# A change to a kernel

A Trainium2 kernel in raw Bass. Each change is traced through the code before it is run; then its result is given, and at the end why.

## The inputs

From the reference program:

~~~python
D_MODEL = 1024
BATCH = 1
SEQ = 1024
DEPTH = 1
DEC_BATCH = 8
DEC_SEQ = 1
PAST_LEN = 2048
PAGE_SIZE = 128
FFN_DIM = 2816
RWKV_HEADS = 8
RWKV_HEAD = 64
RWKV_DIM = RWKV_HEADS * RWKV_HEAD
DECAY_LORA = 64
ICLR_LORA = 64
GATE_LORA = 128
RWKV_PROJ = 3 * RWKV_DIM + DECAY_LORA + ICLR_LORA + GATE_LORA
LNX_EPS = 64e-5
MLA_HEADS = 8
QK_NOPE = 64
QK_ROPE = 32
V_HEAD = 64
Q_LORA = 768
KV_LORA = 256
CACHE_W = KV_LORA + QK_ROPE
MLA_SCALE = (QK_NOPE + QK_ROPE) ** -0.5
ROPE_BASE = 10000.0
Q_BLOCK = 128
MEM_TOKENS = 256
MEM_HEADS = 4
MEM_HEAD_DIM = 128
MEM_DIM = MEM_HEADS * MEM_HEAD_DIM
N_BRANCH = 3
IN_PROJ = RWKV_PROJ + Q_LORA + KV_LORA + QK_ROPE + MEM_DIM + N_BRANCH * D_MODEL
IN_SPLITS = (RWKV_PROJ,
             RWKV_PROJ + Q_LORA,
             RWKV_PROJ + Q_LORA + KV_LORA,
             RWKV_PROJ + Q_LORA + KV_LORA + QK_ROPE,
             RWKV_PROJ + Q_LORA + KV_LORA + QK_ROPE + MEM_DIM)
RMS_EPS = 1e-6
PAGE_POOL_SPARE = 4
~~~

The reference program's inputs, by name, type and shape:

~~~text
x_prompt: float32 [1, 1024, 1024]
x_sample: float32 [8, 1, 1024]
cache_mla: float32 [1, 160, 128, 288]
state_rwkv: float32 [1, 8, 8, 64, 64]
state_shift: float32 [1, 8, 1792]
cache_mem_k: float32 [1, 8, 256, 4, 128]
cache_mem_v: float32 [1, 8, 256, 4, 128]
page_table: int32 [8, 16]
mem_prompt: float32 [1, 256, 1024]
ffn1_pre: float32 [1, 1024]
ffn1_post: float32 [1, 1024]
ffn1_gate: float32 [1, 1024, 2816]
ffn1_up: float32 [1, 1024, 2816]
ffn1_down: float32 [1, 2816, 1024]
mix_pre: float32 [1, 1024]
mix_post: float32 [1, 1024]
w_in: float32 [1, 1024, 6432]
rwkv_mu: float32 [1, 1792]
rwkv_w0: float32 [1, 512]
rwkv_w2: float32 [1, 64, 512]
rwkv_a0: float32 [1, 512]
rwkv_a2: float32 [1, 64, 512]
rwkv_g2: float32 [1, 128, 512]
rwkv_k_k: float32 [1, 512]
rwkv_k_a: float32 [1, 512]
rwkv_r_k: float32 [1, 8, 64]
rwkv_lnx_g: float32 [1, 512]
rwkv_lnx_b: float32 [1, 512]
rwkv_w_o: float32 [1, 512, 1024]
mla_q_norm: float32 [1, 768]
mla_w_qb: float32 [1, 768, 768]
mla_kv_norm: float32 [1, 256]
mla_w_uk: float32 [1, 256, 8, 64]
mla_w_uv: float32 [1, 256, 8, 64]
mla_w_o: float32 [1, 512, 1024]
mem_norm: float32 [1, 1024]
mem_w_k: float32 [1, 1024, 512]
mem_w_v: float32 [1, 1024, 512]
mem_w_o: float32 [1, 512, 1024]
w_out: float32 [1, 1024, 1024]
ffn2_pre: float32 [1, 1024]
ffn2_post: float32 [1, 1024]
ffn2_gate: float32 [1, 1024, 2816]
ffn2_up: float32 [1, 1024, 2816]
ffn2_down: float32 [1, 2816, 1024]
~~~

## The kernel

This version passes the check below. Parts that the changes do not touch are left out, as marked.

~~~python
import numpy as np
import concourse.bass as bass
from concourse import mybir
from contextlib import ExitStack
F32 = mybir.dt.float32
ALU = mybir.AluOpType
ACT = mybir.ActivationFunctionType
AX = mybir.AxisListType
P = 128
D = 1024
DT = D // P
SEQ = 1024
DEC = 8
T = SEQ + DEC
# ... lines 15 to 19 left out
class Count:
    def __init__(self, k, name):
        self.sem = k.nc.alloc_semaphore(name=name)
        k.semaphores.append(self.sem)
        self.n = 0
    def up(self, instruction, by=1):
        instruction.then_inc(self.sem, by)
        self.n += by
        return self.n
# ... lines 29 to 32 left out
        before, k.semaphores = k.semaphores, []
# ... lines 34 to 61 left out
    bank = [k.ps[s][:, :].rearrange("p (f t) -> p f t", f=4) for s in range(4)]
# ... lines 63 to 113 left out
def store_y(k, src):
# ... lines 115 to 120 left out
    bank = [k.ps[s][:, :].rearrange("p (f t) -> p f t", f=4) for s in range(4)]
    copied = Count(k, "y_lhs_copied")
    lhs = k.C[:, 0:2, 0:D].rearrange("p s (f t) -> p s f t", f=DT)
    with nc.Block() as block:
        @block.scalar
        def _(act):
            with act.Fori(0, n_tiles // 2) as pair:
                i = pair * 2
                for s in range(2):
                    act.wait_ge(transposed.sem, 2 * i + 2 * s + 2)
                    nc.scalar.activation(lhs[:, s], src[:, :, bass.ds((i + s) * P, P)], ACT.Copy).then_inc(copied.sem, 1)
# ... lines 132 to 181 left out
class InverseRms:
# ... lines 183 to 187 left out
        self.sums = k.ps[7][:, 0:n // 2 * 16].rearrange("p (i j) -> p j i", j=16)
        self.full = cols // P
        self.factor = k.psum_flat[:, 0:cols]
        self.act_s = Steps(k, name + "_squares", [("sq", f) for f in range(n)] + ["root"])
        self.dve_s = Steps(k, name + "_pairs", [("pair", i) for i in range(n // 2)] + ["sum", "inverse"])
        self.pe_s = Steps(k, name + "_sums", list(range(n // 2)) + ["spread"])
        self.chain = Count(k, name + "_inverse_chain")
    def columns(self, op):
        ins = op(self.k.rms_col[:, 0:self.full], self.sums[:, 0:self.full, :])
# ... lines 197 to 209 left out
    def on_dve(self, dve):
        for i in range(self.n // 2):
            a, b = self.slots[i % 2]
            self.act_s.wait(dve, ("sq", 2 * i + 1))
# ... lines 214 to 217 left out
        ins = self.columns(lambda out, x: self.k.nc.vector.reciprocal(out, out))
# ... lines 219 to 238 left out
def rms_norm(k, name, src, n, gain, dst=None, residual=None, half=1.0, cols=T, to_src=False, fetch=None):
# ... lines 240 to 246 left out
    with nc.Block() as block:
# ... lines 248 to 257 left out
        def add(eng, f):
# ... lines 259 to 281 left out
def project(k, name, x, kt, w_dram, col0, n, out):
# ... lines 283 to 288 left out
    def load(sp, s, i):
        sp.dma_start(w[:, s], src[:, :, bass.ds(col0 + i * P, P)]).then_inc(landed[s].sem, 16)
# ... lines 291 to 325 left out
        self.sem = k.nc.alloc_semaphore(name=name)
        k.semaphores.append(self.sem)
        self.steps, self.per, self.primed, self.at = list(steps), len(steps), primed, 0
# ... lines 329 to 334 left out
    def wait(self, eng, step, it=0, before=0):
        n = self.steps.index(step) + 1 + self.per * (int(self.primed) - before)
        eng.wait_ge(self.sem, it * self.per + n)
RH, RN = 8, 64
RD = RH * RN
RT = RD // P
RPROJ = 3 * RD + 64 + 64 + 128
RPT = RPROJ // P
CH = 64
# ... lines 344 to 357 left out
        self.banks = (6, 7, 0)
# ... lines 359 to 376 left out
def rwkv_vectors(k):
# ... lines 378 to 385 left out
    pe_s = Steps(k, "vec_products", [(m, j) for j in J for m in "za"] + ["sums"] + [("spread", j) for j in J])
    norms = HeadNorms(k)
    act_s = Steps(k, "vec_functions", ["tanh", "gate"] + [(m, j) for j in J for m in "sa"] +
                  ["root"] + [(m, j) for j in J for m in ("up", "down", "prev")])
    dve_s = Steps(k, "vec_elementwise", [(m, j) for j in J for m in ("sq",)] + ["inverse"] +
                  [("kn", j) for j in J] + [(m, j) for j in J for m in ("cum", "scaled")])
# ... lines 392 to 397 left out
    with nc.Block() as block:
# ... lines 399 to 404 left out
        def _(pe):
# ... lines 406 to 421 left out
            for j in J:
                dve_s.wait(pe, ("sq", j))
# ... lines 424 to 431 left out
        def _(act):
            act_s.done(nc.scalar.activation(low[0:64], low[0:64], ACT.Tanh), "tanh")
            act_s.done(nc.scalar.activation(gl, gl, ACT.Sigmoid), "gate")
            for j in J:
                pe_s.wait(act, ("z", j))
                for g in G:
                    ins = nc.scalar.activation(s_[:, j, grp(g)], k.ps[g][:, 0:TG], ACT.Sigmoid,
                                               bias=k.w0[:, j:j + 1])
                act_s.done(ins, ("s", j))
                pe_s.wait(act, ("a", j))
                for g in G:
                    ins = nc.scalar.activation(a_[:, j, grp(g)], k.ps[3 + g][:, 0:TG], ACT.Sigmoid,
                                               bias=k.a0[:, j:j + 1])
                act_s.done(ins, ("a", j))
            pe_s.wait(act, "sums")
# ... lines 447 to 453 left out
        def _(dve):
            def link(ins):
                chain.up(ins)
                dve.wait_ge(chain.sem, chain.n)
# ... lines 458 to 460 left out
                dve_s.done(nc.vector.tensor_tensor(k.A[:, 4 + j], kn[:, j], kn[:, j], ALU.mult), ("sq", j))
# ... lines 462 to 464 left out
            for j in J:
                pe_s.wait(dve, ("spread", j))
                norm = k.A[:, 4 + j]
                at = 512 * 3 * (j % 2)
# ... lines 469 to 491 left out
def rwkv_scan(k):
# ... lines 493 to 506 left out
    X = k.rw
# ... lines 508 to 519 left out
    bank = [[k.ps[4 * s + b][:, :] for b in range(4)] for s in R2]
    def half(b, lo, c):
        return b[:, lo:lo + RT * c].rearrange("p (h c) -> p h c", h=RT)
    pe_s = Steps(k, "scan_products",
                 [(m, s) for s in R2 for m in ("gram", "turned")] +
                 [(m, s, l) for l in LV for m in ("Y", "Z") for s in R2][:-1] +
                 [("W", 0), ("Z", 1, LV[-1]), ("U", 0), ("S", 0), ("W", 1), ("U", 1), ("O", 0), ("S", 1), ("O", 1)],
                 primed=True)
    act_s = Steps(k, "scan_copies",
                  [("turned", s) for s in R2] + [("Y", s, l) for l in LV for s in R2] +
                  [(m, s) for s in R2 for m in "WU"] + [("O", s) for s in R2], primed=True)
    dve_s = Steps(k, "scan_masks_and_sums",
                  [("gram", s) for s in R2] + [("first", s) for s in R2] +
                  [("T", s, l) for l in LV for s in R2] + [("state", s) for s in R2], primed=True)
# ... lines 534 to 538 left out
    with nc.Block() as block:
        @block.gpsimd
        def _(pool):
            nc.gpsimd.memset(ST[0][:, :, :], 0.0).then_inc(zeroed.sem, 1)
            with pool.Fori(0, NCH // 2) as it:
                for s in R2:
                    pe_s.wait(pool, ("O", s), it, before=1)
                    dve_s.wait(pool, ("state", s), it, before=1)
                    at = bass.ds((it * 2 + s) * CH, CH)
# ... lines 548 to 562 left out
        def _(pe):
            pe_s.prime(pe)
            pe.wait_ge(zeroed.sem, 1)
            def settled():
                pe.sem_inc(settled_at.sem, 1)
# ... lines 568 to 688 left out
        def _(dve):
            dve_s.prime(dve)
            with dve.Fori(0, NCH // 2) as it:
# ... lines 692 to 699 left out
                for s in R2:
# ... lines 701 to 703 left out
                    nc.vector.tensor_tensor(Tm[s], Tm[s], k.ident4, ALU.add).then_inc(chain.sem, 1)
# ... lines 705 to 717 left out
                for s in R2:
                    pe_s.wait(dve, ("S", s), it)
# ... lines 720 to 727 left out
def rwkv_sample_step(k):
# ... lines 729 to 731 left out
    W = k.W[:, :, :].rearrange("p s c -> p (s c)")
    S = W[:, 0:2048].rearrange("p (i j) -> p i j", j=RN)
# ... lines 734 to 757 left out
    with nc.Block() as block:
        @block.sync
        def _(sp):
            sp.dma_start(S, state).then_inc(state_landed.sem, 16)
# ... lines 762 to 773 left out
            sp.dma_start(state_out, S).then_inc(stored.sem, 16)
# ... lines 775 to 812 left out
        def _(dve):
            def link(ins):
                chain.up(ins)
                dve.wait_ge(chain.sem, chain.n)
# ... lines 817 to 828 left out
            nc.vector.tensor_tensor(S, S, tmp, ALU.add).then_inc(stepped.sem, 1)
            dve.wait_ge(stepped.sem, 1)
            link(nc.vector.tensor_tensor(tmp, S, over_rows(0), ALU.mult))
            nc.vector.tensor_reduce(o, tmp, AX.X, ALU.add).then_inc(stepped.sem, 1)
@stage
def rwkv_finish(k):
# ... lines 835 to 838 left out
    pe_s = Steps(k, "fin_sums", [x for j in range(RT + 1) for x in
                 ([("mean", j), ("bonus", j)] if j < RT else []) + ([("var", j - 1)] if j else [])] +
                 ["sums"] + [(m, j) for j in J for m in ("spread", "g")])
    act_s = Steps(k, "fin_functions", [("sq", j) for j in J] + ["root"] + [("g", j) for j in J])
    dve_s = Steps(k, "fin_elementwise", [x for j in J for x in [("rk", j), ("centred", j), ("bonus", j)]] + ["inverse"] +
                  [("norm", j) for j in J])
# ... lines 845 to 849 left out
    with nc.Block() as block:
# ... lines 851 to 854 left out
        def _(pe):
            pe.wait_ge(landed.sem, 16)
            for j in range(RT + 1):
# ... lines 858 to 870 left out
                if j:
                    act_s.wait(pe, ("sq", j - 1))
# ... lines 873 to 887 left out
        def _(act):
# ... lines 889 to 891 left out
            pe_s.wait(act, "sums")
            act_s.done(norms.each(lambda c, x: nc.scalar.activation(c, x, ACT.Sqrt, scale=1.0 / RN,
                                                                    bias=k.lnx_eps[0:2 * RT, 0:1])), "root")
# ... lines 895 to 900 left out
        def _(dve):
            def link(ins):
                chain.up(ins)
                dve.wait_ge(chain.sem, chain.n)
# ... lines 905 to 970 left out
def ffn_core(k, name, w_gate, w_up, w_down):
# ... lines 972 to 982 left out
    pe_s = Steps(k, name + "_products", gu_steps + dn_steps, primed=True)
# ... lines 984 to 986 left out
    act_s = Steps(k, name + "_functions", steps_of(("sig", "hi")), primed=True)
    dve_s = Steps(k, name + "_sums", steps_of(("silu", "h", "lo")) + dn_steps, primed=True)
# ... lines 989 to 994 left out
    def load(sp, u, i):
# ... lines 996 to 1000 left out
        for m in range(2):
            sp.dma_start(raw[u][:, m * D:(m + 1) * D].rearrange("p (f c) -> p f c", f=DT),
                         gu_src[m][:, :, bass.ds((i * 2 + t) * P, P)]).then_inc(landed[u].sem, 16)
    with nc.Block() as block:
# ... lines 1005 to 1008 left out
        def _(sp):
# ... lines 1010 to 1013 left out
            def refill(u, it, i):
                dve_s.wait(sp, ("w", u), it)
                sp.sem_inc(k.settled.sem, 1)
# ... lines 1017 to 1133 left out
class SplitWeights:
# ... lines 1135 to 1143 left out
    def loads(self, sp):
        self.load(sp, 0, 0)
        self.load(sp, 1, 1)
        if self.n > 2:
            with sp.Fori(0, self.n // 2 - 1) as it:
                for s in range(2):
                    sp.wait_ge(self.low_made[s].sem, it + 1)
                    sp.sem_inc(self.k.settled.sem, 1)
# ... lines 1152 to 1155 left out
    def low(self, dve, s, m):
        dve.wait_ge(self.high_made[s].sem, m + 1)
        self.k.nc.vector.tensor_tensor(self.parts[s][:, 1, :], self.raw[s], self.parts[s][:, 0, :].bitcast(F32),
                                       ALU.subtract).then_inc(self.low_made[s].sem, 1)
# ... lines 1160 to 1168 left out
        ins = k.nc.tensor.matmul(out, parts[:, a, cols], k.XR[:, b, f, grp(g)],
                                 start=first and n == 0, stop=last and n == 2)
# ... lines 1171 to 1228 left out
def rwkv_project(k):
# ... lines 1230 to 1246 left out
    before = k.sq[:, 1, 0:RPT * DEC].rearrange("p (j b) -> p j b", b=DEC)
# ... lines 1248 to 1250 left out
    with nc.Block() as block:
# ... lines 1252 to 1309 left out
        def _(dve):
# ... lines 1311 to 1318 left out
            def once(it, last):
                for s in range(2):
# ... lines 1321 to 1333 left out
                    nc.vector.tensor_copy(k.mu_now[:, 0:1], k.mu[:, bass.ds(j, 1)]).then_inc(chain.sem, 1)
# ... lines 1335 to 1356 left out
MH_, RT_ = 8, 4
NOPE, ROPE, VH = 64, 32, 64
QH = NOPE + ROPE
QL, KVL = 768, 256
QT, KT = QL // P, KVL // P
CW = KVL + ROPE
MLA_SCALE = QH ** -0.5
PAST, PAGE = 2048, 128
NPAGE = PAST // PAGE
MEM, MH = 256, 4
MTOK = MEM // P
MEM_SCALE = P ** -0.5
# ... lines 1369 to 1372 left out
NEG = -1e30
# ... lines 1374 to 1384 left out
    pe_s = Steps(k, "pe_products", ["key", "swap"] + [("rows", i) for i in range(NQ + 1)])
    act_s = Steps(k, "pe_copies", ["w", "key"] + [("rows", i) for i in range(NQ + 1)])
    dve_s = Steps(k, "pe_rotated", ["w", "cos", "sin", "key"])
# ... lines 1388 to 1461 left out
def prompt_attention(k, name, mla):
# ... lines 1463 to 1469 left out
    scale = MLA_SCALE if mla else MEM_SCALE
# ... lines 1471 to 1488 left out
    order = []
    for i in range(nq + 2):
        order += [("S", i)] * (i < nq) + [("T", i - 1)] * (1 <= i <= nq) + [("O", i - 2)] * (i >= 2)
    pe_s = Steps(k, name + "_products",
                 [(s, x) for s in S2 for x in (head_steps[:-1] + ["swap", "v"] if mla else head_steps) + order],
                 primed=True)
    act_s = Steps(k, name + "_functions",
                  [(s, x) for s in S2 for x in head_steps + [y for y in order for y in
                   ([("exp", y[1])] if y[0] == "S" else [("T", y[1])] if y[0] == "T" else [("O", y[1])])]],
                  primed=True)
    dve_s = Steps(k, name + "_softmax",
                  [(s, x) for s in S2 for x in ["q"] + [(m, i) for i in range(nq) for m in ("max", "prob")]],
                  primed=True)
# ... lines 1502 to 1504 left out
    per_chain = 2 * ((1 if mla else 0) + 2 * nq)
    with nc.Block() as block:
        @block.sync
        def _(sp):
            with sp.Fori(0, heads // 2) as it:
                for s in S2:
                    h = it * 2 + s
                    pe_s.wait(sp, (s, "v" if mla else ("q", NT - 1)), it, before=1)
                    if mla:
                        sp.dma_start(wq[s], k.io["mla_w_qb"][0].rearrange("(f p) n -> p f n", p=P)[:, :, bass.ds(h * QH, QH)])\
                            .then_inc(landed[s].sem, 16)
                        sp.dma_start(wk[s], k.io["mla_w_uk"][0].rearrange("(f p) h n -> p f (h n)", p=P)
                                     [:, :, bass.ds(h * NOPE, NOPE)]).then_inc(landed[s].sem, 16)
                        sp.dma_start(wv[s], k.io["mla_w_uv"][0].rearrange("(f p) h n -> p f (h n)", p=P)
                                     [:, :, bass.ds(h * VH, VH)]).then_inc(landed[s].sem, 16)
                    else:
                        sp.dma_start(wq[s].rearrange("p (f c) -> p f c", f=DT),
                                     k.io["w_in"][0].rearrange("(f p) n -> p f n", p=P)
                                     [:, :, bass.ds(COL_MEM + h * P, P)]).then_inc(landed[s].sem, 16)
        if not mla:
            @block.gpsimd
            def _(pool):
                with pool.Fori(0, heads // 2) as it:
                    for s in S2:
                        pe_s.wait(pool, (s, ("q", NT - 1)), it, before=1)
                        pool.wait_ge(landed[s].sem, it * 16 + 16)
                        pool.sem_inc(k.settled.sem, 1)
# ... lines 1532 to 1537 left out
                        pool.sem_inc(k.settled.sem, 1)
# ... lines 1539 to 1543 left out
        def _(pe):
            def settled():
                pe.sem_inc(k.settled.sem, 1)
            pe_s.prime(pe)
            with pe.Fori(0, heads // 2) as it:
                for s in S2:
# ... lines 1550 to 1566 left out
                    if mla:
                        for g in G:
                            for f in range(KT):
                                ins = nc.tensor.matmul(k.ps[3 + g][0:NOPE, 0:TG], wk[s][:, f], k.C[:, 14 + f, grp(g)],
                                                       start=(f == 0), stop=(f == KT - 1))
                            pe_s.done(ins, (s, ("k", g)))
                        act_s.wait(pe, (s, ("q", NT - 1)), it)
                        settled()
# ... lines 1575 to 1578 left out
                        for t in range(NQ):
                            for f in range(KT):
                                ins = nc.tensor.matmul(k.ps[7][:, t * VH:(t + 1) * VH],
                                                       k.C[:, 14 + f, t * P:(t + 1) * P], wv[s][:, f],
                                                       start=(f == 0), stop=(f == KT - 1))
# ... lines 1584 to 1586 left out
                    for m, i in order:
                        if m == "S":
# ... lines 1589 to 1592 left out
                            if i >= 2:
                                act_s.wait(pe, (s, ("exp", i - 2)), it)
                            for b in range((keys[i] + 511) // 512):
# ... lines 1596 to 1601 left out
                                if last:
                                    ins = nc.tensor.matmul(out[:, n - P:n], k.ident[:, :], k.causal[:, :],
                                                           start=False, stop=True)
                        elif m == "T":
# ... lines 1606 to 1608 left out
                            for b in range(blocks[i]):
                                ins = nc.tensor.transpose(k.ps[4 + b // 4][:, (b % 4) * P:(b % 4 + 1) * P],
                                                          prob[i % 2][:, b * P:(b + 1) * P], k.ident[:, :])
                        else:
# ... lines 1613 to 1616 left out
                            settled()
# ... lines 1618 to 1623 left out
        def _(act):
            act_s.prime(act)
            with act.Fori(0, heads // 2) as it:
                for s in S2:
# ... lines 1628 to 1639 left out
                    for m, i in order:
                        if m == "S":
                            dve_s.wait(act, (s, ("max", i)), it)
                            act_s.done(nc.scalar.activation(prob[i % 2][:, 0:keys[i]], k.psw[i % 2][:, 0:keys[i]],
                                                            ACT.Exp, scale=scale, bias=k.nmax[:, i % 2:i % 2 + 1],
                                                            accum_out=k.rsum[:, i % 2:i % 2 + 1]), (s, ("exp", i)))
                        elif m == "T":
# ... lines 1647 to 1649 left out
                        else:
                            pe_s.wait(act, (s, ("O", i)), it)
                            lo = VH * s if mla else 0
                            at = bass.ds(it, 1) if mla else bass.ds(it * 2 + s, 1)
                            out = (k.A[:, 0:4] if mla else k.C[:, 8:12])[lo:lo + wide, at, i * P:(i + 1) * P]
# ... lines 1655 to 1658 left out
        def _(dve):
            dve_s.prime(dve)
            with dve.Fori(0, heads // 2) as it:
                links[0] = 0
                def link(ins):
                    links[0] += 1
                    ins.then_inc(chain.sem, 1)
                    dve.wait_ge(chain.sem, it * per_chain + links[0])
                for s in S2:
                    q_s = (k.q_dec if mla else k.qm_dec)[0:depth, bass.ds(it * 2 + s, 1), :]
                    q_cols = q_buf[s][0:depth, SEQ:T].rearrange("p (a t) -> p a t", a=1)
                    if mla:
                        pe_s.wait(dve, (s, "swap"), it)
                        act_s.wait(dve, (s, ("q", NT - 1)), it)
                        for g in G:
                            nc.vector.tensor_tensor(k.sq[pe_rows, 0, grp(g)], k.ps[g][pe_rows, 0:TG], sin[:, grp(g)],
                                                    ALU.mult)
                        link(nc.vector.tensor_tensor(k.sq[pe_rows, 1, :], q_buf[s][pe_rows, :], cos, ALU.mult))
                        dve_s.done(nc.vector.tensor_tensor(q_buf[s][pe_rows, :], k.sq[pe_rows, 0, :],
                                                           k.sq[pe_rows, 1, :], ALU.add), (s, "q"))
# ... lines 1679 to 1683 left out
                    for i in range(nq):
                        nmax, rsum = k.nmax[:, i % 2:i % 2 + 1], k.rsum[:, i % 2:i % 2 + 1]
                        pe_s.wait(dve, (s, ("S", i)), it)
                        link(nc.vector.tensor_reduce(nmax, k.psw[i % 2][:, 0:keys[i]], AX.X, ALU.max))
                        dve_s.done(nc.vector.tensor_scalar(nmax, nmax, -scale, None, ALU.mult), (s, ("max", i)))
                        act_s.wait(dve, (s, ("exp", i)), it)
                        link(nc.vector.reciprocal(rsum, rsum))
                        dve_s.done(nc.vector.tensor_scalar(prob[i % 2][:, 0:keys[i]], prob[i % 2][:, 0:keys[i]],
                                                           rsum, None, ALU.mult), (s, ("prob", i)))
            assert 2 * links[0] == per_chain * 2
@stage
def decode_attention(k):
    nc = k.nc
    NS = 4
    ng = NPAGE // 4
    wuk = k.C[:, 0, 0:KT * 512].rearrange("p (f c) -> p f c", f=KT)
    wuv = k.C[:, 1, 0:KT * 512].rearrange("p (f c) -> p f c", f=KT)
    cache = k.Bc
    wukT = k.W[0:NOPE, 0, 0:MH_ * KVL].rearrange("p (h c) -> p h c", h=MH_)
    cT = [[k.W[:, 1 - z, 512 * f:512 * (f + 1)] for f in range(KT + 1)] for z in range(2)]
    turned = [k.ps[0:3], k.ps[3:6]]
    nT = k.W[:, 1, 1536:1540]
    misc = k.W[:, 1, 1600:2816]
# ... lines 1707 to 1730 stand in the diff
    qpe_moved = Count(k, "dec_qpe_moved")
    landed = [Count(k, f"dec_cache_landed{s}") for s in range(NS)]
    landed_sw = [Count(k, f"dec_cache_landed_sw{s}") for s in range(NS)]
    pe_s = Steps(k, "dec_products", order, primed=True)
# ... lines 1735 to 1743 stand in the diff
        if s:
            steps.wait(eng, (s - 1, x), it)
        else:
            steps.wait(eng, (NS - 1, x), it, before=1)
    def pages(eng, it, s, part):
        b = it * NS + s
        pe_s.wait(eng, (s, "ctx"), it, before=1)
        eng.sem_inc(pages_may_land.sem, 1)
        with eng.Fori(0, NPAGE // 4) as pair:
            at = []
            for i in range(2):
                page = pair * 4 + (2 * i + part)
                at.append(eng.value_load(k.pages[0:1, bass.ds(b * NPAGE + page, 1)], min_val=0, max_val=n_phys - 1))
            for i in range(2):
                eng.dma_start(cache[:, s, bass.ds(pair * 4 + (2 * i + part), 1), :],
                              k.io["cache_mla"][0, bass.ds(at[i], 1)].rearrange("a p c -> p a c"))\
                    .then_inc((landed_sw if part else landed)[s].sem, 16)
    with nc.Block() as block:
        @block.sync
        def _(sp):
# ... lines 1764 to 1766 left out
            with sp.Fori(0, DEC // NS) as it:
                for s in range(NS):
                    pages(sp, it, s, 0)
                    sp.dma_start(cache[0:1, s, NPAGE, :], k.io["rows_sample"][0, bass.ds(it * NS + s, 1), 0, :])\
                        .then_inc(landed[s].sem, 16)
        @block.gpsimd
        def _(pool):
            with pool.Fori(0, DEC // NS) as it:
                for s in range(NS):
                    pages(pool, it, s, 1)
        @block.tensor
        def _(pe):
            def settled():
                pe.sem_inc(k.settled.sem, 1)
            pe.wait_ge(setup.sem, 32)
            for j in range(4):
                for i in range(4):
                    h, f = (4 * j + i) // KT, (4 * j + i) % KT
                    ins = nc.tensor.transpose(k.ps[j][0:NOPE, i * P:(i + 1) * P], wuk[:, f, h * NOPE:(h + 1) * NOPE],
                                              k.ident[:, :])
                set_pe.done(ins, ("wukT", j))
            set_act.wait(pe, ("wukT", 3))
            for f in range(KT):
                for h in range(MH_):
                    ins = nc.tensor.matmul(k.ps[4][:, (f * MH_ + h) * DEC:(f * MH_ + h + 1) * DEC],
                                           wukT[:, h, f * P:(f + 1) * P], k.q_dec[0:NOPE, h, :], start=True, stop=True)
            set_pe.done(ins, "qlat")
            pe_s.prime(pe)
            set_act.wait(pe, "qlat")
            with pe.Fori(0, DEC // NS) as it:
                for s, x in order:
                    if x == ("T", 0):
                        pe.wait_ge(landed[s].sem, (it + 1) * (16 * (NPAGE // 2 + 1)))
                        pe.wait_ge(landed_sw[s].sem, (it + 1) * (8 * NPAGE))
                    if x[0] == "T":
                        g = x[1]
                        for done in (act_s, dve_s):
                            if g >= 2:
                                done.wait(pe, (s, ("T", g - 2)), it)
                            else:
                                wait_before(done, pe, s, ("T", g + 2), it)
                        for f in range(KT + 1):
                            n = P if f < KT else ROPE
                            for i in range(4):
                                ins = nc.tensor.transpose(turned[g % 2][f][0:n, i * P:(i + 1) * P],
                                                          cache[:, s, 4 * g + i, f * P:f * P + n], k.ident[:, :])
                    elif x[0] == "S":
# ... lines 1814 to 1827 stand in the diff
                        for f in range(KT + 1):
                            n = P if f < KT else ROPE
                            ins = nc.tensor.transpose(own_turned[0:n, f:f + 1], cache[0:1, s, NPAGE, f * P:f * P + n],
                                                      k.ident[0:1, 0:1])
                    elif x == "nS":
                        act_s.wait(pe, (s, "nT"), it)
# ... lines 1834 to 1861 stand in the diff
                    ins = nc.tensor.matmul(k.ps[0][lo:lo + VH, (h // 2) * DEC:(h // 2 + 1) * DEC],
                                           wuv[:, f, h * VH:(h + 1) * VH], ctx[:, f, h, :],
                                           start=(f == 0), stop=(f == KT - 1))
            ins.then_inc(out_pe.sem, 1)
        def wait_turned(eng, s, g, it):
            pe_s.wait(eng, (s, ("T", g)), it)
            if g >= 2:
                pe_s.wait(eng, (s, ("S", g - 2)), it)
            else:
                wait_before(pe_s, eng, s, ("S", g + 2), it)
        @block.scalar
        def _(act):
            for j in range(4):
                set_pe.wait(act, ("wukT", j))
                dst = k.W[0:NOPE, 0, 512 * j:512 * (j + 1)]
                set_act.done(nc.scalar.activation(dst, k.ps[j][0:NOPE, :], ACT.Copy), ("wukT", j))
            set_pe.wait(act, "qlat")
            for f in range(KT):
                ins = nc.scalar.activation(qlat[:, f].rearrange("p b h -> p h b"),
                                           k.ps[4][:, f * 64:(f + 1) * 64].rearrange("p (h b) -> p h b", h=MH_), ACT.Copy)
            set_act.done(ins, "qlat")
            act_s.prime(act)
            with act.Fori(0, DEC // NS) as it:
                for s, x in act_order:
                    if x[0] == "T":
                        g = x[1]
                        wait_turned(act, s, g, it)
                        nc.scalar.activation(cT[g % 2][0], turned[g % 2][0][:, :], ACT.Copy)
                        ins = nc.scalar.activation(cT[g % 2][2][0:ROPE], turned[g % 2][2][0:ROPE, :], ACT.Copy)
                    elif x == "nT":
# ... lines 1892 to 1900 stand in the diff
        @block.vector
        def _(dve):
            set_act.wait(dve, "qlat")
            dve.wait_ge(qpe_moved.sem, 16)
            dve_s.prime(dve)
            with dve.Fori(0, DEC // NS) as it:
                links[0] = 0
                def link(ins):
                    links[0] += 1
                    ins.then_inc(chain.sem, 1)
                    dve.wait_ge(chain.sem, it * per_chain + links[0])
                for s, x in dve_order:
                    if x == "q":
                        wait_before(pe_s, dve, s, ("S", ng - 1), it)
                        nc.vector.tensor_copy(q_now[:, 0:KT, :].unsqueeze(2), qlat[:, :, bass.ds(it * NS + s, 1), :])
                        ins = nc.vector.tensor_copy(q_now[0:ROPE, KT, :].unsqueeze(2), qpe[:, :, bass.ds(it * NS + s, 1)])
                    elif x[0] == "T":
# ... lines 1918 to 1949 stand in the diff
    mT = k.C[:, 8:10, :].rearrange("p a t -> p (a t)")[:, 0:DT * MEM].rearrange("p (f t) -> p f t", f=DT)
    w = [k.C[:, 13 + 4 * m:17 + 4 * m, :].rearrange("p a t -> p (a t)")[:, 0:4096].rearrange("p (f c) -> p f c", f=DT)
         for m in range(2)]
    raw = [k.W[:, t, 0:D] for t in range(MTOK)]
    rows = [k.C[:, 10, 0:MTOK * 512].rearrange("p (t c) -> p t c", t=MTOK), k.memV]
    landed = Count(k, "mem_landed")
    wlanded = Count(k, "mem_w_landed")
    low_landed = Count(k, "mem_u_low_landed")
    pe_s = Steps(k, "mem_turned", range(4))
    act_s = Steps(k, "mem_copied", range(4))
    with nc.Block() as block:
        @block.sync
        def _(sp):
            for t in range(MTOK):
                sp.dma_start(raw[t], k.io["mem_prompt"][0, t * P:(t + 1) * P, :]).then_inc(landed.sem, 16)
            for m, src in enumerate((k.io["mem_w_k"], k.io["mem_w_v"])):
                sp.dma_start(w[m], src[0].rearrange("(f p) n -> p f n", p=P)).then_inc(wlanded.sem, 16)
        @block.gpsimd
        def _(pool):
            pool.dma_start(k.XR[:, 1], k.u_low).then_inc(low_landed.sem, 16)
        @block.tensor
        def _(pe):
            pe.wait_ge(landed.sem, 32)
            for x in range(4):
                t, q = divmod(x, 2)
                for f in range(4):
                    ins = nc.tensor.transpose(k.ps[x][:, f * P:(f + 1) * P], raw[t][:, (4 * q + f) * P:(4 * q + f + 1) * P],
                                              k.ident[:, :])
                pe_s.done(ins, x)
        @block.scalar
        def _(act):
            for x in range(4):
                t, q = divmod(x, 2)
                pe_s.wait(act, x)
                act_s.done(nc.scalar.activation(mT[:, 4 * q:4 * q + 4, t * P:(t + 1) * P],
                                                k.ps[x][:, :].rearrange("p (f t) -> p f t", f=4), ACT.Copy), x)
    rms_norm(k, "mem_norm", mT, DT, gain, cols=MEM)
    pe_s = Steps(k, "mem_multiplied", [(m, t) for m in range(2) for t in range(MTOK)] + ["kT0", "kT1"])
    act_s = Steps(k, "mem_rows", [(m, t) for m in range(2) for t in range(MTOK)] + ["kT0", "kT1"])
    stored = Count(k, "mem_stored")
    with nc.Block() as block:
        @block.tensor
        def _(pe):
            pe.wait_ge(wlanded.sem, 32)
            for m in range(2):
                for t in range(MTOK):
                    for f in range(DT):
                        ins = nc.tensor.matmul(k.ps[2 * m + t][:, :], mT[:, f, t * P:(t + 1) * P], w[m][:, f, :],
# ... lines 1998 to 2000 left out
            for t in range(MTOK):
                for h in range(MH):
                    ins = nc.tensor.transpose(k.ps[4 + t][:, h * P:(h + 1) * P], rows[0][:, t, h * P:(h + 1) * P],
                                              k.ident[:, :])
# ... lines 2005 to 2027 left out
def decode_memory(k):
# ... lines 2029 to 2031 left out
    NS = 4
    keys = [k.spare_w[:, 3072 + D * i:3072 + D * (i + 1)].rearrange("p (t c) -> p t c", t=MTOK) for i in range(NS)]
    vals = [k.C[:, i, 0:D].rearrange("p (t c) -> p t c", t=MTOK) for i in (12, 13, 14, 15, 16, 18, 19, 20)]
    prod = k.C[:, 17, 0:1024].rearrange("p (t c) -> p t c", t=MTOK)
    sc = k.W[:, 1, 0:64].rearrange("p (b t h) -> p b t h", b=DEC, t=MTOK)
    mx, m1, dg = k.W[:, 1, 64:96], k.W[0:32, 1, 96:97], k.W[0:32, 1, 100:132]
    rs = k.W[:, 1, 132:164]
    pe_s = Steps(k, "dm_products", ["q"] + [("laid", b) for b in B8] + ["mT", "mB", "sum"] + [("o", b) for b in B8])
    act_s = Steps(k, "dm_copies", ["q", "exp"])
    dve_s = Steps(k, "dm_softmax", [("s", b) for b in B8] + ["mx", "diag", "sub", "rs", "out"])
    klanded = [Count(k, f"dm_keys_landed{s}") for s in range(NS)]
# ... lines 2043 to 2046 left out
    with nc.Block() as block:
        @block.sync
        def _(sp):
            for b in range(NS):
                sp.dma_start(keys[b], rows(k.io["cache_mem_k"], b)).then_inc(klanded[b].sem, 16)
            for b in range(NS):
# ... lines 2053 to 2055 left out
                sp.dma_start(keys[b], rows(k.io["cache_mem_k"], b + NS)).then_inc(klanded[b].sem, 16)
        @block.tensor
        def _(pe):
            for h in range(MH):
                ins = nc.tensor.transpose(k.ps[0][0:DEC, h * P:(h + 1) * P], k.qm_dec[:, h, :], k.ident[:, :])
            pe_s.done(ins, "q")
            act_s.wait(pe, "q")
            for b in B8:
                if b >= 2:
                    dve_s.wait(pe, ("s", b - 2))
                pe_s.done(nc.tensor.matmul(k.ps[6 + b % 2][:, :], k.ident[0:DEC, b:b + 1].to_broadcast([DEC, P]), qrow,
                                           start=True, stop=True), ("laid", b))
            dve_s.wait(pe, "mx")
            pe_s.done(nc.tensor.transpose(k.ps[1][0:32, 0:P], mx, k.ident[:, :]), "mT")
            dve_s.wait(pe, "diag")
            pe_s.done(nc.tensor.matmul(k.ps[2][:, 0:32], k.ones[0:32, :], dg, start=True, stop=True), "mB")
            act_s.wait(pe, "exp")
            pe_s.done(nc.tensor.matmul(k.ps[3][:, 0:64], k.ones[:, :], sc.rearrange("p b t h -> p (b t h)"),
                                       start=True, stop=True), "sum")
            for b in B8:
                pe.wait_ge(vlanded[b].sem, 16)
                for h in range(MH):
                    for t in range(MTOK):
                        ins = nc.tensor.matmul(k.ps[4][:, b * MH + h:b * MH + h + 1], vals[b][:, t, h * P:(h + 1) * P],
                                               sc[:, b, t, h:h + 1], start=(t == 0), stop=(t == MTOK - 1))
                pe_s.done(ins, ("o", b))
        @block.scalar
        def _(act):
            pe_s.wait(act, "q")
            act_s.done(nc.scalar.activation(qrow, k.ps[0][0:DEC, :], ACT.Copy), "q")
            dve_s.wait(act, "sub")
            act_s.done(nc.scalar.activation(sc, sc, ACT.Exp, scale=MEM_SCALE), "exp")
        @block.vector
        def _(dve):
            def link(ins):
                chain.up(ins)
                dve.wait_ge(chain.sem, chain.n)
            for b in B8:
                dve.wait_ge(klanded[b % NS].sem, 16 * (b // NS + 1))
# ... lines 2095 to 2097 left out
                link(nc.vector.tensor_tensor(prod, keys[b % NS], k.ps[6 + b % 2].unsqueeze(1).to_broadcast([P, MTOK, 512]),
                                             ALU.mult))
                dve_s.done(nc.vector.tensor_reduce(sc[:, b], prod.rearrange("p t (h c) -> p t h c", h=MH), AX.X, ALU.add),
                           ("s", b))
            dve_s.wait(dve, ("s", DEC - 1))
            dve_s.done(nc.vector.tensor_tensor(mx.rearrange("p (b h) -> p b h", b=DEC), sc[:, :, 0], sc[:, :, 1], ALU.max),
                       "mx")
            pe_s.wait(dve, "mT")
            link(nc.vector.tensor_reduce(m1, k.ps[1][0:32, 0:P], AX.X, ALU.max))
            dve_s.done(nc.vector.tensor_scalar(dg, k.ident[0:32, 0:32], m1, None, ALU.mult), "diag")
            pe_s.wait(dve, "mB")
            top = k.ps[2][:, 0:32].rearrange("p (b h) -> p b h", b=DEC)
            dve_s.done(nc.vector.tensor_tensor(sc, sc, top.unsqueeze(2).to_broadcast([P, DEC, MTOK, MH]), ALU.subtract),
                       "sub")
            pe_s.wait(dve, "sum")
            sums = k.ps[3][:, 0:64].rearrange("p (b t h) -> p b h t", b=DEC, t=MTOK)
            link(nc.vector.tensor_reduce(rs.rearrange("p (b h) -> p b h", b=DEC), sums, AX.X, ALU.add))
            dve_s.done(nc.vector.reciprocal(rs, rs), "rs")
            dve_s.wait(dve, "rs")
# ... lines 2117 to 2121 left out
def merge(k):
# ... lines 2123 to 2133 left out
    pe_s = Steps(k, "merge_products", steps, primed=True)
    act_s = Steps(k, "merge_functions", work, primed=True)
    dve_s = Steps(k, "merge_sums", [x for m in work for x in ([m] if m[0] == "w" or m[0] == 0 else [("mult",) + m, m])],
                  primed=True)
# ... lines 2138 to 2150 left out
    with nc.Block() as block:
        @block.sync
        def _(sp):
# ... lines 2154 to 2158 left out
            def refill(j, last):
                for b in B3:
                    if b:
                        dve_s.wait(sp, ("w", b), j)
                        sp.sem_inc(k.settled.sem, 1)
                        load_gate(sp, b, j + 1)
                    pe_s.wait(sp, (b, NT - 1), j)
                    sp.sem_inc(k.settled.sem, 1)
                    load_out(sp, b, j + 1)
                if not last:
                    dve_s.wait(sp, ("w", 0), j)
                    sp.sem_inc(k.settled.sem, 1)
# ... lines 2171 to 2243 left out
                    dve_s.done(nc.vector.tensor_tensor(t, t, x, ALU.mult), ("mult",) + m)
# ... lines 2245 to 2273 left out
def build(nc, dram, outs):
# ... lines 2275 to 2278 left out
    with ExitStack() as ctx:
        k.ctx = ctx
        def sb(name, shape):
            return ctx.enter_context(nc.sbuf_tensor(name, shape, F32))
        base = (nc.sbuf_base + 31) // 32 * 32
        sb("area", [P, (3 * DT + 4) * T + 18 * D + 8])
        def at(name, shape, first, dtype=F32):
# ... lines 2286 to 2294 left out
        k.spare_w = at("spare_w", [P, 15 * RT * P], (2 * DT + FT) * T)
        k.wraw = at("wraw", [P, 3, 2 * D], (3 * DT + 4) * T + 12 * D)
        k.rs, k.sq = sb("rs", [P, T]), sb("sq", [P, 2, T])
        k.t3 = k.sq[:, :, :].rearrange("p a t -> p (a t)")[:, 0:NT * TG].rearrange("p (g t) -> p g t", g=NT)
        k.t6 = k.sq[:, :, :].rearrange("p a t -> p (a t)").rearrange("p (g t) -> p g t", g=2 * NT)
        k.ident, k.ones, k.headones = sb("ident", [P, P]), sb("ones", [P, P]), sb("headones", [P, P])
# ... lines 2301 to 2338 left out
        at, v = 0, {}
# ... lines 2340 to 2349 left out
        with nc.Block() as block:
            @block.gpsimd
            def _(pool):
                nc.gpsimd.memset(k.ones[:, :], 1.0).then_inc(ms.sem, 1)
# ... lines 2354 to 2398 left out
~~~

## The check

Each version is built for the chip and then run in the instruction-level simulator with its race detector on. The run must end, and the outputs must be finite and agree with the reference within bounds. A version can fail by a data race, a semaphore race, a deadlock, NaN or inf, wrong values, a read of memory that it has not written, or a refusal by the build. The simulator fills memory that was never written with NaN and refuses most reads of bytes that still belong to an earlier tile. The race detector takes semaphore waits and drains, with what follows from them, as order. Queue order serves between TensorE's matmuls and transposes, except in the row-tile case below; on another engine it does not order a compute instruction's write after an earlier compute instruction's read, whatever the distance. It also counts as data races, when nothing orders them, two engines on one PSUM bank and 32-partition quadrant, reads included; two matmuls from different row tiles of one tiling mode into one bank and quadrant; and two Pool instructions in which different Q7 cores both read or both write the same 16 partitions, the cores being counted from each operand's start partition. A wait on an engine's compute instruction covers its earlier compute instructions. Most reads of SBUF or PSUM bytes last written under another tensor's name are refused, padding included.

## Change 1, to the kernel above

~~~diff
--- before.py
+++ after.py
@@ -1707,24 +1707,25 @@
     qlat = misc[:, 0:KT * 64].rearrange("p (f b h) -> p f b h", f=KT, b=DEC)
     qpe = misc[0:ROPE, 128:192].rearrange("p (h b) -> p h b", b=DEC)
     q_now = misc[:, 192:192 + 24].rearrange("p (f h) -> p f h", f=3)
-    sc = misc[:, 256:256 + 136].rearrange("p (g h) -> p g h", h=MH_)
-    mx, m8, dg = misc[:, 400:408], misc[0:8, 408:409], misc[0:8, 416:424]
-    rs = misc[:, 432:440]
+    NK = PAST + 1
+    sc = k.sq[0:MH_, :, :].rearrange("p a t -> p (a t)")[:, 0:NK]
+    tops, ntop, total, rs = misc[0:MH_, 400:405], misc[0:MH_, 408:409], misc[0:MH_, 412:413], misc[0:MH_, 416:417]
+    scT = misc[:, 256:256 + 136].rearrange("p (g h) -> p g h", h=MH_)
+    ctx_rows = k.spare_w[0:MH_, 5632:5632 + DEC * KVL].rearrange("p (b c) -> p b c", b=DEC)
     ctx = misc[:, 448:448 + 128].rearrange("p (f h b) -> p f h b", f=KT, h=MH_)
-    scores, own_score = k.ps[6][:, 0:128], k.ps[6][0:1, 128:136]
-    own_turned, tops_turned, tops = k.ps[7][:, 0:4], k.ps[7][0:MH_, 8:8 + P], k.ps[7][:, 136:144]
-    sums, context = k.ps[7][:, 256:392], k.ps[7][:, 400:400 + KT * MH_]
-    order = []
+    scores = k.ps[6][0:MH_, :]
+    own_turned, own_score = k.ps[7][:, 0:4], k.ps[7][0:MH_, 4:5]
+    weights_turned, context = k.ps[7][:, 8:144], k.ps[7][0:MH_, 256:512]
+    order, act_order, dve_order = [], [], []
     for s in range(NS + 1):
         def of(slot, *steps):
             return [(slot, x) for x in steps] if 0 <= slot < NS else []
-        order += of(s, ("T", 0)) + of(s - 1, "mT") + of(s, ("T", 1)) + of(s - 1, "mB") + of(s, ("S", 0), ("T", 2))
-        order += of(s - 1, "ctx") + of(s, ("S", 1), ("T", 3), "nT", ("S", 2), "nS", ("S", 3))
-    act_order, dve_order = [], []
-    for s in range(NS + 1):
-        act_order += of(s, ("T", 0), ("T", 1)) + of(s - 1, "exp") + of(s, ("T", 2), ("T", 3), "nT")
-        dve_order += of(s, "q", ("T", 0)) + of(s - 1, "diag") + of(s, ("T", 1)) + of(s - 1, "sub") + of(s, ("T", 2))
-        dve_order += of(s - 1, "rs", "ctx") + of(s, ("T", 3), "mx")
+        order += of(s, ("T", 0)) + of(s - 1, "pT") + of(s, ("T", 1)) + of(s - 1, "ctx")
+        order += of(s, ("S", 0), ("T", 2), ("S", 1), "nT", ("T", 3), ("S", 2), "nS", ("S", 3))
+        act_order += of(s - 1, "exp") + of(s, ("T", 0)) + of(s - 1, "pT")
+        act_order += of(s, ("T", 1), ("c", 0), ("T", 2), ("c", 1), "nT", ("T", 3), ("c", 2), ("c", 3))
+        dve_order += of(s, "q", ("T", 0), ("T", 1)) + of(s - 1, "ctx")
+        dve_order += of(s, ("m", 0), ("T", 2), ("m", 1), ("T", 3), ("m", 2), "own", ("m", 3), "top")
     setup = Count(k, "dec_setup_landed")
     set_pe = Steps(k, "dec_setup_products", [("wukT", j) for j in range(4)] + ["qlat"])
     set_act = Steps(k, "dec_setup_copies", [("wukT", j) for j in range(4)] + ["qlat"])
@@ -1735,9 +1736,10 @@
     act_s = Steps(k, "dec_copies", act_order, primed=True)
     dve_s = Steps(k, "dec_softmax", dve_order, primed=True)
     chain = Count(k, "dec_chain")
-    per_chain = 4 * NS
+    per_chain = 2 * NS
     pages_may_land = Count(k, "dec_pages_may_land")
     out_pe = Count(k, "dec_out_multiplied")
+    ctx_turned, ctx_copied = Count(k, "dec_ctx_turned"), Count(k, "dec_ctx_copied")
     links = [0]
     n_phys = k.io["cache_mla"].shape[1]
     def wait_before(steps, eng, s, x, it):
@@ -1814,14 +1816,15 @@
                         g = x[1]
                         act_s.wait(pe, (s, ("T", g)), it)
                         dve_s.wait(pe, (s, ("T", g)), it)
-                        if g == 0:
-                            wait_before(dve_s, pe, s, "mx", it)
-                        for i in range(4):
-                            for f in range(KT + 1):
-                                n = P if f < KT else ROPE
-                                o = (4 * g + i) * MH_
-                                ins = nc.tensor.matmul(scores[:, o:o + MH_], cT[g % 2][f][0:n, i * P:(i + 1) * P],
-                                                       q_now[0:n, f, :], start=(f == 0), stop=(f == KT))
+                        if g:
+                            act_s.wait(pe, (s, ("c", g - 1)), it)
+                        else:
+                            wait_before(act_s, pe, s, ("c", ng - 1), it)
+                        settled()
+                        for f in range(KT + 1):
+                            n = P if f < KT else ROPE
+                            ins = nc.tensor.matmul(scores, q_now[0:n, f, :], cT[g % 2][f][0:n, :],
+                                                   start=(f == 0), stop=(f == KT))
                     elif x == "nT":
                         wait_before(dve_s, pe, s, "ctx", it)
                         settled()
@@ -1834,28 +1837,32 @@
                         settled()
                         for f in range(KT + 1):
                             n = P if f < KT else ROPE
-                            ins = nc.tensor.matmul(own_score, nT[0:n, f:f + 1], q_now[0:n, f, :],
+                            ins = nc.tensor.matmul(own_score, q_now[0:n, f, :], nT[0:n, f:f + 1],
                                                    start=(f == 0), stop=(f == KT))
-                    elif x == "mT":
-                        dve_s.wait(pe, (s, "mx"), it)
+                    elif x == "pT":
+                        act_s.wait(pe, (s, "exp"), it)
                         settled()
-                        ins = nc.tensor.transpose(tops_turned, mx, k.ident[:, :])
-                    elif x == "mB":
-                        dve_s.wait(pe, (s, "diag"), it)
+                        for g in range(NPAGE):
+                            nc.tensor.transpose(weights_turned[:, g * MH_:(g + 1) * MH_], sc[:, g * P:(g + 1) * P],
+                                                k.ident[0:MH_, 0:MH_])
+                        ins = nc.tensor.transpose(weights_turned[0:1, NPAGE * MH_:(NPAGE + 1) * MH_], sc[:, PAST:NK],
+                                                  k.ident[0:MH_, 0:MH_])
+                    else:
+                        act_s.wait(pe, (s, "pT"), it)
                         settled()
-                        ins = nc.tensor.matmul(tops, k.ones[0:8, :], dg, start=True, stop=True)
-                    else:
-                        act_s.wait(pe, (s, "exp"), it)
-                        nc.tensor.matmul(sums, k.ones[:, :], sc.rearrange("p g h -> p (g h)"), start=True, stop=True)
-                        for f in range(KT):
-                            out = context[:, f * MH_:(f + 1) * MH_]
-                            for g in range(NPAGE):
-                                nc.tensor.matmul(out, cache[:, s, g, f * P:(f + 1) * P], sc[:, g, :],
-                                                 start=(g == 0), stop=False)
-                            ins = nc.tensor.matmul(out, cache[0:1, s, NPAGE, f * P:(f + 1) * P], sc[0:1, NPAGE, :],
-                                                   start=False, stop=True)
+                        for g in range(NPAGE):
+                            nc.tensor.matmul(context, scT[:, g, :], cache[:, s, g, 0:KVL], start=(g == 0), stop=False)
+                        ins = nc.tensor.matmul(context, scT[0:1, NPAGE, :], cache[0:1, s, NPAGE, 0:KVL],
+                                               start=False, stop=True)
                     pe_s.done(ins, (s, x))
             dve_s.wait(pe, (NS - 1, "ctx"), DEC // NS - 1)
+            for b in range(DEC):
+                for f in range(KT):
+                    at = (f * DEC + b) * MH_
+                    ins = nc.tensor.transpose(k.ps[1][:, at:at + MH_], ctx_rows[:, b, f * P:(f + 1) * P],
+                                              k.ident[0:MH_, 0:MH_])
+            ins.then_inc(ctx_turned.sem, 1)
+            pe.wait_ge(ctx_copied.sem, 1)
             for h in range(MH_):
                 lo = (h % 2) * VH
                 for f in range(KT):
@@ -1892,9 +1899,19 @@
                         pe_s.wait(act, (s, "nT"), it)
                         nc.scalar.activation(nT[:, 0:2], own_turned[:, 0:2], ACT.Copy)
                         ins = nc.scalar.activation(nT[0:ROPE, 2:3], own_turned[0:ROPE, 2:3], ACT.Copy)
+                    elif x[0] == "c":
+                        g = x[1]
+                        pe_s.wait(act, (s, ("S", g)), it)
+                        ins = nc.scalar.activation(sc[:, g * 512:(g + 1) * 512], scores, ACT.Copy)
+                    elif x == "pT":
+                        pe_s.wait(act, (s, "pT"), it)
+                        nc.scalar.activation(scT[:, 0:NPAGE, :], weights_turned[:, 0:NPAGE * MH_]
+                                             .rearrange("p (g h) -> p g h", h=MH_), ACT.Copy)
+                        ins = nc.scalar.activation(scT[0:1, NPAGE, :], weights_turned[0:1, NPAGE * MH_:], ACT.Copy)
                     else:
-                        dve_s.wait(act, (s, "sub"), it)
-                        ins = nc.scalar.activation(sc, sc, ACT.Exp, scale=MLA_SCALE)
+                        dve_s.wait(act, (s, "top"), it)
+                        act_s.wait(act, (s, ("c", ng - 1)), it)
+                        ins = nc.scalar.activation(sc, sc, ACT.Exp, scale=MLA_SCALE, bias=ntop, accum_out=total)
                     act_s.done(ins, (s, x))
             act.wait_ge(out_pe.sem, 1)
             nc.scalar.activation(k.A[:, 0:4, SEQ:T], k.ps[0][:, 0:4 * DEC].rearrange("p (j b) -> p j b", b=DEC), ACT.Copy)
@@ -1918,32 +1935,28 @@
                         g = x[1]
                         wait_turned(dve, s, g, it)
                         ins = nc.vector.tensor_copy(cT[g % 2][1], turned[g % 2][1][:, :])
-                    elif x == "mx":
-                        link(nc.vector.memset(sc[:, NPAGE, :], NEG))
-                        pe_s.wait(dve, (s, ("S", ng - 1)), it)
-                        nc.vector.tensor_copy(sc[:, 0:NPAGE, :], scores.rearrange("p (g h) -> p g h", h=MH_))
-                        link(nc.vector.tensor_copy(sc[0:1, NPAGE, :], own_score))
-                        ins = nc.vector.tensor_reduce(mx, sc.rearrange("p g h -> p h g"), AX.X, ALU.max)
-                    elif x == "diag":
-                        pe_s.wait(dve, (s, "mT"), it)
-                        link(nc.vector.tensor_reduce(m8, tops_turned, AX.X, ALU.max))
-                        ins = nc.vector.tensor_scalar(dg, k.ident[0:8, 0:8], m8, None, ALU.mult)
-                    elif x == "sub":
-                        pe_s.wait(dve, (s, "mB"), it)
-                        ins = nc.vector.tensor_tensor(sc, sc, tops.unsqueeze(1).to_broadcast([P, NPAGE + 1, MH_]),
-                                                      ALU.subtract)
-                    elif x == "rs":
+                    elif x[0] == "m":
+                        g = x[1]
+                        act_s.wait(dve, (s, ("c", g)), it)
+                        ins = nc.vector.tensor_reduce(tops[:, g:g + 1], sc[:, g * 512:(g + 1) * 512], AX.X, ALU.max)
+                    elif x == "own":
+                        pe_s.wait(dve, (s, "nS"), it)
+                        nc.vector.tensor_copy(tops[:, ng:ng + 1], own_score)
+                        ins = nc.vector.tensor_copy(sc[:, PAST:NK], own_score)
+                    elif x == "top":
+                        dve_s.wait(dve, (s, ("m", ng - 1)), it)
+                        link(nc.vector.tensor_reduce(ntop, tops, AX.X, ALU.max))
+                        ins = nc.vector.tensor_scalar(ntop, ntop, -MLA_SCALE, None, ALU.mult)
+                    else:
                         pe_s.wait(dve, (s, "ctx"), it)
-                        link(nc.vector.tensor_reduce(rs, sums.rearrange("p (g h) -> p h g", h=MH_), AX.X, ALU.add))
-                        ins = nc.vector.reciprocal(rs, rs)
-                    else:
-                        dve_s.wait(dve, (s, "rs"), it)
-                        ins = nc.vector.tensor_tensor(ctx[:, :, :, bass.ds(it * NS + s, 1)],
-                                                      context.rearrange("p (f h a) -> p f h a", f=KT, a=1),
-                                                      rs.unsqueeze(1).unsqueeze(3).to_broadcast([P, KT, MH_, 1]),
-                                                      ALU.mult)
+                        link(nc.vector.reciprocal(rs, total))
+                        ins = nc.vector.tensor_scalar(ctx_rows[:, bass.ds(it * NS + s, 1), :],
+                                                      context.rearrange("p (a c) -> p a c", a=1), rs, None, ALU.mult)
                     dve_s.done(ins, (s, x))
             assert links[0] == per_chain
+            dve.wait_ge(ctx_turned.sem, 1)
+            nc.vector.tensor_copy(ctx, k.ps[1][:, 0:KT * DEC * MH_].rearrange("p (f b h) -> p f h b", f=KT, b=DEC))\
+                .then_inc(ctx_copied.sem, 1)
 @stage
 def memory_keys(k, gain):
     nc = k.nc
~~~

### Trace

1. Hunks in order.
 - Views: `sc` moves to `k.sq[0:8]`, 2049 columns. `scT` takes misc 256:392. `tops`, `ntop`, `total`, `rs` sit at misc 400 to 417. `ctx_rows` is `k.spare_w[0:8, 5632:7680]`. `scores` is bank 6 [8, 512], and bank 7 holds `own_turned`, `own_score`, `weights_turned`, `context`.
 - The three order lists are new.
 - `per_chain` becomes 8, and `ctx_turned` and `ctx_copied` appear.
 - PE: S, nS, pT, ctx and a tail of transposes into bank 1.
 - ACT: c, pT, exp.
 - DVE: m, own, top, ctx and a tail copy.

2. Extents. `k.sq` flattened has 2·1032 = 2064 columns, and NK = 2049 fits. `k.spare_w` is 15·4·128 = 7680 wide, and 5632+8·256 = 7680 ends exactly at its edge. `weights_turned` 8:144 is 136 = 17·8 columns. `context` 256:512 ends at the bank's edge. In misc, 392 < 400, 417 < 448, and `ctx` ends at 576 of 1216. Inside each parent there is no overlap.
 Does spare_w from 5632 alias something live? The `at(...)` lines that place W and C are left out, so this cannot be fully checked. `W[:, :, :]` indexes two slots up to 2816, and 2·2816 = 5632, which suggests that `ctx_rows` starts right after W. decode_memory puts `keys` at 3072 of spare_w beside `k.W[:, 1, 0:164]`, which agrees (2816+164 = 2980). No printed line shows a conflict.

3. Operand shapes.
 - S: stationary `q_now[0:n, f, :]` [n, 8], moving `cT[..][0:n, :]` [n, 512], out [8, 512], which is one bank.
 - nS: [n, 8] by [n, 1] gives [8, 1].
 - pT: in [8, 128] with identity [8, 8] gives [128, 8]; the last is [8, 1] to [1, 8].
 - ctx: [128, 8] by [128, 256] gives [8, 256], with a K=1 closing product.
 - Tail: [8, 128] to [128, 8] at columns (f·8+b)·8, the last ending at 128. The copy reads them as `(f b h) -> p f h b` into `ctx`'s f h b. The index agrees.
 Key order: column 512g+128i+p is page 4g+i, and pT cuts 128-column pieces in page order, matching `cache[:, s, g]`.

4. Dispatch on strings. ACT tests "T", "nT", then `x[0] == "c"`; its remaining strings are "pT" and "exp", which start with p and e. DVE's "own", "top", "ctx" start with o, t, c, and DVE tests only "T" and "m". PE's else receives only "ctx". Each done follows its list's order.

5. Deadlock. For slot s:
 - PE: T0, pT(s-1), T1, ctx(s-1), S0, T2, S1, nT, T3, S2, nS, S3.
 - ACT: exp(s-1), T0, pT(s-1), T1, c0, T2, c1, nT, T3, c2, c3.
 - DVE: q, T0, T1, ctx(s-1), m0, T2, m1, T3, m2, own, m3, top.
 PE pT needs exp(s-1), which needs top(s-1), which needs m3, hence c3 and S3 of s-1; all lie earlier. PE ctx needs ACT pT; before it stands ACT T0, which needs PE T0 and S2(s-1). S0 needs both T0 copies and c3(s-1). S1 needs c0, which needs S0. DVE m0 needs c0 and T2 needs S0, so DVE reaches T2 before PE needs it for S2. PE nT needs DVE ctx(s-1), which needs PE ctx(s-1), earlier. S2 needs c1, which needs S1. nS needs ACT nT. Own needs nS, m3 needs c3. No cycle. At s=0, it=0 `wait_before` gives value index+1, met by the priming; at it=1 it gives per+index+1, the earlier trip's step. For s=4 only pT(3), ctx(3), exp(3) run, in matching places.

6. Bank 7 collisions, since PE, ACT and DVE all use quadrant 0. PE pT writes; ACT pT reads; PE ctx waits for `(s, "pT")`; DVE ctx reads after PE ctx; PE nT waits `wait_before(dve_s, pe, s, "ctx", it)`; ACT nT reads; `act_s.wait(pe, (s, "nT"), it)` holds nS; DVE own reads after nS. Next comes PE pT(s), which waits exp(s), which waits top(s), after own on DVE. A closed ring.
 Bank 6: S(g) waits c(g-1), S0 waits c3 of the slot before, and only ACT reads.

7. Written bits. Several starts clear the bank 7 bits, as the Trainium skill's PSUM page says of `first_mm`: bits only, not data. The context group runs g=0..15 and the own row without an interposed start. The nS group is likewise whole. Each region is read before its next rewrite.

8. `sc` hazards. ACT c0(s) writes 0:512 after ACT exp(s-1) read it; queue order does not serve on ACT. Between them ACT waits for PE pT(s-1), which waited for exp(s-1), so both the read by exp and the PE reads are closed. DVE m reads of s-1 precede top(s-1), waited for by exp. DVE own(s) overwrites column 2048 after DVE ctx(s-1) waited for PE ctx, hence after pT and exp. Exp reads all 2049 columns: 2048 from c0..c3, guarded by `act_s.wait(act, (s, ("c", ng - 1)), it)`, and one from own, covered by top. Nothing unwritten is read.

9. `scT`: ACT pT(s) waits PE pT(s), behind PE ctx(s-1), and TensorE completes in order. Row NPAGE is written and read on partition 0 only.

10. DVE's small tiles. `tops` writes by m0(s) follow the reduce of top(s-1), which `link` waited out. The reduce itself is behind `dve_s.wait(dve, (s, ("m", ng - 1)), it)`, covering own. `ntop` rewritten by top(s): its reader exp(s-1) is closed through ctx(s-1).
 Is `rs` safe? ctx(s)'s reciprocal writes it after ctx(s-1)'s tensor_scalar read it, both on DVE. PE nT(s) waits for DVE ctx(s-1), and own(s) waits for PE nS(s), so it is ordered. `total` rewritten by exp(s) follows top(s), after the linked reciprocal of s-1.

11. Chain: one link in top, one in ctx, four slots, giving 8 = `per_chain`; the second trip waits for 8+links.

12. Buffers kept: q(s+1) waits PE S3(s), and nS(s) stands before S3, so both readers are covered. Pages reload after PE ctx of the trip before, still the last cache reader.

13. Tail. PE waits DVE ctx(3) of the last trip, which covers all eight `ctx_rows` and DVE's bank 1 reads. ACT's bank 0 reads ended before S2(3). DVE copies after `ctx_turned`, PE multiplies after `ctx_copied`. The ACT output copy still waits for `out_pe`.

14. Values: exp(scale·x − scale·max), with the row sum from `accum_out`, divided at ctx; the bias is [8, 1] on the same partitions. This matches softmax.

15. Weighing: no printed line leaves a fault. The riskiest new access is ACT's c0 rewriting `sc` after exp and the pT transposes, closed by `pe_s.wait(act, (s, "pT"), it)`. What remains is the unseen placement of W and C relative to spare_w. The forecast is a pass.

Verdict before the run: it passes the check (chance of passing: 85 in 100).

### Result

The version passed the check.

## Why change 1 passed

A near version failed with a data race:

~~~text
PsumBankConflict: PSUM bank conflict (core 0): Activation READ(banks) and the earlier DVE READ(banks) both use PSUM bank 6, partitions 0-31, and nothing orders them: the earlier instruction is DVE instruction #1393 and engine Activation is only synchronized with DVE instructions through #1391.
Prior Instruction I-7934 : DVE TensorReduce wait:S[dec_products]>=R[DVE_tmp_7931] out=[dt.float32@W_52_set+4816:[[5632, 8], [1, 1]]] in=[dt.float32@banks_set+3072:[[4096, 8], [1, 512]]] op=AluOpType.max axis=AxisListType.X  update:S[dec_softmax]++1
[cut]
~~~

From that version to this one:

~~~diff
--- before.py
+++ after.py
@@ -1817,9 +1817,8 @@
                         act_s.wait(pe, (s, ("T", g)), it)
                         dve_s.wait(pe, (s, ("T", g)), it)
-                        for done, m in ((act_s, "c"), (dve_s, "m")):
-                            if g:
-                                done.wait(pe, (s, (m, g - 1)), it)
-                            else:
-                                wait_before(done, pe, s, (m, ng - 1), it)
+                        if g:
+                            act_s.wait(pe, (s, ("c", g - 1)), it)
+                        else:
+                            wait_before(act_s, pe, s, ("c", ng - 1), it)
                         settled()
                         for f in range(KT + 1):
@@ -1938,6 +1937,7 @@
                         ins = nc.vector.tensor_copy(cT[g % 2][1], turned[g % 2][1][:, :])
                     elif x[0] == "m":
-                        pe_s.wait(dve, (s, ("S", x[1])), it)
-                        ins = nc.vector.tensor_reduce(tops[:, x[1]:x[1] + 1], scores, AX.X, ALU.max)
+                        g = x[1]
+                        act_s.wait(dve, (s, ("c", g)), it)
+                        ins = nc.vector.tensor_reduce(tops[:, g:g + 1], sc[:, g * 512:(g + 1) * 512], AX.X, ALU.max)
                     elif x == "own":
                         pe_s.wait(dve, (s, "nS"), it)
~~~

The place likeliest to break is bank 6, where `scores` has one writer, PE. The Trainium skill's PSUM page says ScalarE and VectorE may not be in one bank and quadrant at once, reads included; the message applies the same rule.

In the near version, `m` waited only for `("S", x[1])` and reduced `scores` directly. The printed ACT copy `("c", g)` also waits only for `(s, ("S", g))`, so nothing ordered the two readers. The message names a DVE TensorReduce max on `banks_set+3072` (6·512, bank 6), with ACT synchronized only through DVE #1391, not #1393. It does not name the ACT instruction; the copy `("c", g)` is likely. PE's waits on both `c` and `m` guarded only the next matmul.

Here `m` reduces `sc[:, g * 512:(g + 1) * 512]` in SBUF after `act_s.wait(dve, (s, ("c", g)), it)`. ACT becomes the only reader of bank 6, so PE needs only `c` before rewriting it. The new SBUF reads are ordered before the in-place exp by `dve_s.wait(act, (s, "top"), it)`, since `top` first waits for `("m", ng - 1)`. After exp, the next slot's copy follows ACT's wait for PE's `pT`.

On a chip. No chip run of this version is shown, and a pass in the simulator leaves that open.

The trace in hindsight. The forecast was right. Step 6 decided it: in bank 6 "only ACT reads", and S(g) waits for c(g-1). Step 8 closed the SBUF side that the reduce moved to.

Step 2 rested on left-out lines: that `ctx_rows` starts "right after W" was inferred. The near message shows W's partition step as 5632, which confirms 2·2816 but not where `spare_w` starts relative to W. The pass settles for the simulator that `ctx_rows` there spoils nothing the check compares, along with the new step orders and `per_chain` of 8.

To carry over. When a second engine is given a reduction over a PSUM result that another engine is copying out, check that the two readers are ordered with each other, not only after the matmul. Reading the SBUF copy behind a wait on that copy removes the second PSUM reader.
